# A change to a kernel

A Trainium2 kernel in raw Bass. Each change is traced through the code before it is run; then its result is given, and at the end why.

## The inputs

From the reference program:

~~~python
D_MODEL = 1024
BATCH = 1
SEQ = 512
DEPTH = 1
DEC_BATCH = 8
DEC_SEQ = 1
PAST_LEN = 1024
PAGE_SIZE = 128
HEAD_DIM = 64
POOL_WINDOWS = (2, 4, 8, 16)
POOL_WIDTH = D_MODEL // 4
POOL_GROUP = POOL_WIDTH // len(POOL_WINDOWS)
POOL_STATE = max(POOL_WINDOWS) - 1
NSA_WIDTH = D_MODEL // 2
NSA_HEADS = NSA_WIDTH // HEAD_DIM
NSA_KV_HEADS = 2
NSA_REP = NSA_HEADS // NSA_KV_HEADS
N_BRANCH = 3
CMP_BLOCK = 32
CMP_STRIDE = 16
CMP_HIDDEN = 2 * HEAD_DIM
SEL_BLOCK = 64
SEL_TOPK = 16
CMP_PER_SEL = SEL_BLOCK // CMP_STRIDE
WINDOW = 512
FORCE_BONUS = 1000.0
MEM_LEN = 256
MEM_WIDTH = D_MODEL - POOL_WIDTH - NSA_WIDTH
MEM_HEADS = 4
MEM_HEAD_DIM = MEM_WIDTH // MEM_HEADS
ROPE_DIM = HEAD_DIM // 4
ROPE_THETA = 500000.0
N_EXPERT_GROUPS = 4
EXPERTS_PER_GROUP = 8
TOP_K_INNER = 2
EXPERT_FF = 512
Q_BLOCK = 128
N_KV_SLOTS = 4
NSA_KV_WIDTH = N_BRANCH * 2 * NSA_KV_HEADS * HEAD_DIM
GATE_WIDTH = NSA_HEADS * N_BRANCH
EPS = 1e-6
~~~

The reference program's inputs, by name, type and shape:

~~~text
x_prompt: float32 [1, 512, 1024]
x_sample: float32 [8, 1, 1024]
cache_kv: float32 [1, 80, 128, 4, 2, 64]
cache_win: float32 [1, 8, 512, 2, 2, 64]
state_pool: float32 [1, 8, 15, 256]
cache_mem_kv: float32 [1, 8, 256, 2, 4, 64]
page_table: int32 [8, 8]
mem_prompt: float32 [1, 256, 1024]
g_attn: float32 [1, 1024]
w_in: float32 [1, 1024, 1816]
g_q: float32 [1, 64]
g_k: float32 [1, 3, 64]
pe_cmp: float32 [1, 2, 32, 64]
w_cmp1: float32 [1, 2, 2048, 128]
w_cmp2: float32 [1, 2, 128, 64]
w_pool: float32 [1, 4, 64, 64]
s_pool: float32 [1, 256]
g_mem: float32 [1, 1024]
w_mem_kv: float32 [1, 1024, 512]
g_mq: float32 [1, 64]
g_mk: float32 [1, 64]
g_mix: float32 [1, 1024]
w_out: float32 [1, 1024, 1024]
g_ffn: float32 [1, 1024]
w_router1: float32 [1, 1024, 4]
b_router1: float32 [1, 4]
w_router2: float32 [1, 1024, 4, 8]
b_router2: float32 [1, 4, 8]
w_gate: float32 [1, 4, 8, 1024, 512]
w_up: float32 [1, 4, 8, 1024, 512]
w_down: float32 [1, 4, 8, 512, 1024]
~~~

## The kernel

This version passes the check below. Parts that the changes do not touch are left out, as marked.

~~~python
from contextlib import ExitStack
import concourse.bass as bass
from concourse import mybir
F32 = mybir.dt.float32
BF16 = mybir.dt.bfloat16
I32 = mybir.dt.int32
U32 = mybir.dt.uint32
ALU = mybir.AluOpType
ACT = mybir.ActivationFunctionType
AX = mybir.AxisListType
P = 128
D = 1024
KD = D // P
T = 512
NB = 8
PAST = 1024
PAGE = 128
HD = 64
R, G = 4, 2
# ... lines 20 to 27 left out
TILES = T // P
ROWS = [P] * TILES + [NB]
NC_P = T // 16 - 1
NC_S = PAST // 16 - 1
NSEQ = NB + 1
N_ITEMS = 2 + TILES + 1
ORDER = [0, 1, NB] + list(range(2, NB))
HALVES = [(s, hf) for s in ORDER for hf in range(2 if s < NB else 1)]
KP = ORDER.index(NB)
U0, Q0, K0, M0, V0, G0 = 0, 256, 768, 1152, 1408, 1792
ZW = 1816
ZC = ZW // 4
NG = (V0 - Q0) // HD
# ... lines 41 to 44 left out
CAP = 64
NTOK = T + NB
# ... lines 47 to 49 left out
UNIT = KD * FF
# ... lines 51 to 71 left out
C_LAST = C_HALF + 1
# ... lines 73 to 79 stand in the diff
C_PST = C_BAND + 12 * P
C_PDG = C_PST + 4 * NB
BW = C_PDG + 4 * NB
def constants():
# ... lines 84 to 93 left out
    for t in range(5):
        pos = (t * P + i if t < TILES else np.full(P, PAST)).astype(np.float32)
# ... lines 96 to 99 left out
    for w, win in enumerate(WINDOWS):
# ... lines 101 to 103 left out
        before = ((tout + P - tin < win) & (tout + P - tin > 0)) / np.float32(win)
# ... lines 105 to 126 left out
    turn, at = rank // 16, rank % 16
# ... lines 128 to 136 left out
        self.eng, self.sem, self.n = eng, sem, 0
    def then(self, ins):
        self.n += 1
        ins.then_inc(self.sem, 1)
        self.eng.wait_ge(self.sem, self.n)
class Kernel:
    def __init__(self, nc, ins, outs):
        self.nc, self.ins, self.outs = nc, ins, outs
# ... lines 145 to 160 left out
    def c(self, at, n, rows=P):
        return self.consts[0:rows, at:at + n]
    def front_parts(self, sizes):
        parts, at = [], 0
# ... lines 165 to 189 left out
        at = 6 * ZW + D + n_items * NG + 2 * KD
# ... lines 191 to 193 left out
        S = lambda n: self.sem(n, st)
        ident_in, consts_in, gains_in, head_in = S("ident_in"), S("consts_in"), S("gains_in"), S("head_in")
        win_in, wmem_in = [S(f"win_in{j}") for j in range(4)], [S(f"wmem_in{j}") for j in range(2)]
        x_in = [S(f"x_in{j}") for j in range(len(xin))]
# ... lines 198 to 200 left out
        ms_ready, rms_ready, sq_ready, gms_ready, grms_ready, z_done, stored = (S(n) for n in (
            "ms_ready", "rms_ready", "sq_ready", "gms_ready", "grms_ready", "z_done", "stored"))
# ... lines 203 to 207 left out
        xs = [I["mem"][j * P:(j + 1) * P, :] for j in range(2)] + [I["x"][t * P:t * P + ROWS[t], :] for t in tile_of[first:]]
# ... lines 209 to 351 left out
            def root(t):
                act.wait_ge(ms_ready, t + 1)
                nc.scalar.activation(stat[0:rows[t], t, 2:3], stat[0:rows[t], t, 1:2], ACT.Sqrt).then_inc(rms_ready, 1)
# ... lines 355 to 475 left out
        S = lambda n: self.sem(n, st)
# ... lines 477 to 479 left out
        xk, KsT, KwT, KmT, gxk, _, xv, gxv, _, Q, Qm, w2, w2pad, imp, scb, sst, kTn, gat, g64, hbias, zb, _, winK, memK = self.front_parts(
            (3072, 1024, 512, 512, NG3, 182, 3072, NG3, 290, NB * 72, 2 * NB * 36, 128, 256, 96, 64, 16, 16, 24, 3, 2, 256, 35, 1024, 1024))
# ... lines 482 to 506 left out
        ps, z = self.ps, self.z
        sel0, win0, misc, hid, cmp_ = ps[:, 0:2, :], ps[:, 2, :], ps[:, 3, :], ps[:, 6, :], ps[:, 7, :]
        kcT, vc = self.kcT, self.vc
        smp = TILES
        units = {s: 8 if s < NB else 2 for s in ORDER}
# ... lines 512 to 537 left out
            def out(s):
                for u in range(1, units[s], 2):
                    dve.wait_ge(turned, first[s] + u + 1)
                    if u < 4:
                        dst = XT[u % 2][:, slot_of[s], :, :, 32 * (u // 2):32 * (u // 2) + 32]
                        src = ps[:, 5, :].rearrange("p (g m r) -> p g r m", g=G, r=8)
                    else:
                        dst = KsT[:, 512:1024] if u == 5 else KmT[:, :, :].rearrange("p a n -> p (a n)")
                        src = ps[:, 5, :]
                    nc.vector.tensor_copy(dst, src).then_inc(out_d, 1)
# ... lines 548 to 587 left out
            def peak(j, rows, src, mark):
                ch.then(nc.vector.tensor_reduce(sst[0:rows, j, 0:1], src, AX.X, ALU.max))
                ch.then(nc.vector.tensor_scalar(sst[0:rows, j, 1:2], sst[0:rows, j, 0:1], -SCALE, None, ALU.mult))
                marks[mark] = ch.n
# ... lines 592 to 728 left out
            def out(s):
                for u in range(0, units[s], 2):
                    act.wait_ge(turned, first[s] + u + 1)
                    if u < 4:
                        dst = XT[u % 2][:, slot_of[s], :, :, 32 * (u // 2):32 * (u // 2) + 32]
                        src = ps[:, 4, :].rearrange("p (g m r) -> p g r m", g=G, r=8)
                    else:
                        dst, src = KsT[:, 0:512] if u == 4 else KwT[:, :], ps[:, 4, :]
                    nc.scalar.copy(dst, src).then_inc(out_a, 1)
                if s + 2 < NB:
                    act.wait_ge(turned, first[s] + 8)
                    self.load_new_keys(act, s + 2)
# ... lines 741 to 833 left out
            def score(s, part):
                q = Q[:, 64 * s:64 * s + 64]
                if part == 0:
                    if s == 0:
                        pe.wait_ge(q_ready, 1)
                    pe.wait_ge(out_a, (first[s] + 8) // 2)
                    pe.wait_ge(out_d, (first[s] + 8) // 2)
                    nc.tensor.matmul(sel0[0:64, 0, :], q, KsT[:, 0:512], **add)
                    nc.tensor.matmul(win0[64:128, :], q, KwT[:, :], **add)
                elif part == 1:
                    nc.tensor.matmul(sel0[0:64, 1, :], q, KsT[:, 512:1024], **add)
                elif part == 2:
                    for a in range(2):
                        nc.tensor.matmul(misc[64:96, 128:384], Qm[:, a, 32 * s:32 * s + 32], KmT[:, a, :], **add)
                else:
                    for a in range(2):
                        ins = nc.tensor.matmul(misc[0:64, 64 + a:65 + a], q, kTn[:, a, s:s + 1], **add)
                    ins.then_inc(scored, 1)
# ... lines 852 to 983 left out
        (area, mT, mz, mkT, rms, state, w_pool, cols, w_router, gate, stt, sq, xin) = self.front_parts(
            (4 * D, KD * NTOK, 1024, 512, 256, 256, 128, 10, KD * 36, TILES * 24, 6 * 32, 8, 2 * D))
        self.area, self.late_room = area, mT
        self.mT = mT.rearrange("p (k n) -> p k n", k=KD)
# ... lines 988 to 991 left out
        self.state, self.cols = state, cols
# ... lines 993 to 997 left out
        self.w_out, self.rows_g, self.bands = w[:, 0:8192].rearrange("p (k n) -> p k n", k=KD), w[:, 8192:8192 + ROW], w[:, 8192 + ROW:8192 + ROW + BW]
        self.sqT = w[:, 8192 + ROW + BW:8192 + ROW + BW + D].rearrange("p (k n) -> p k n", k=KD)
        self.bands_in, self.mix_consts_in, self.cols_in, self.wout_in = (self.sem(n, self.stack) for n in ("bands_in", "mix_consts_in", "cols_in", "wout_in"))
        self.x4_in = [self.sem(f"x4_in{j}", self.stack) for j in range(TILES + 1)]
        self.rows4 = [self.xin4[:, 0, :], self.xin4[:, 1, :], self.xg[:, 0, :], self.xg[:, 1, :], self.bands[:, 0:D]]
    def kept(self):
        keep, NT = self.spare[:, HALF:], TILES + 1
        one, total, rank, pw, row = (keep[:, sum(KEEP[:j]):sum(KEEP[:j + 1])] for j in range(5))
        return one.rearrange("p (t k e) -> p t k e", t=NT, k=2), total, rank, pw.rearrange("p (t k) -> p t k", t=NT), row
    def load_mix(self, sp):
# ... lines 1008 to 1013 left out
        for i in range(2):
            sp.dma_start(self.rows4[i], I["x"][OUT_ORDER[i] * P:OUT_ORDER[i] * P + P, :]).then_inc(self.x4_in[i], 16)
        sp.dma_start(self.rows_g, I["mix_rows"][D:].partition_broadcast(P)).then_inc(self.wout_in, 16)
        for j in range(2):
            sp.dma_start(self.w_out[:, 4 * j:4 * j + 4, :], I["w_out"].rearrange("(k p) n -> p k n", k=KD)[:, 4 * j:4 * j + 4, :]).then_inc(self.wout_in, 16)
        sp.dma_start(self.w_router, I["w_router"].rearrange("(p k) n -> p k n", k=KD)).then_inc(self.wout_in, 16)
    def attend(self):
        nc, I, O = self.nc, self.ins, self.outs
        st = ExitStack()
        S = lambda n: self.sem(n, st)
        ps, z = self.ps, self.z
# ... lines 1025 to 1027 left out
        mT, mz, mkT, gate, stt, rms, cols, sqT = self.mT, self.mz, self.mkT, self.gate, self.stt, self.rms, self.cols, self.sqT
        probS = self.w_a[:, 0:8192].rearrange("p (b j n) -> p b j n", b=2, j=2)
        probM = self.w_a[:, 8192:10240].rearrange("p (b j n) -> p b j n", b=2, j=2)
        probC = self.w_a[:, 10240:10752].rearrange("p (b j n) -> p b j n", b=2, j=2)
# ... lines 1032 to 1038 stand in the diff
        (mz_in, gclamp, gexp, steps, turned, out_a, out_d) = (S(n) for n in (
            "mz_in", "gate_clamped", "gate_exp", "attend_dve", "qk_turned", "qk_out_a", "qk_out_d"))
        (scores, peaks, exps, factors, weighed, weighed_d, p_turned, p_turned_d, pT_a, pT_d, valued, o_out) = (S(n) for n in (
# ... lines 1042 to 1049 stand in the diff
        for a in range(2):
# ... lines 1051 to 1053 left out
        pre.append(([mz[:, j, 128 * a:128 * a + 128] for a in range(2) for j in range(2)], mkT[:, :, :].rearrange("p a n -> p (a n)")))
# ... lines 1055 to 1080 stand in the diff
        def view(a, u):
            n, w, s = shape(u)
            return a[:, :, 0:n * s].rearrange("p j (n s) -> p j n s", n=n)[:, :, :, 0:w]
        def prob(u):
            t, kind, rs = units[u]
            n, w, s = shape(u)
            if kind == "cmp":
                return view(probC[:, t % 2, :, :], u)
# ... lines 1089 to 1094 stand in the diff
                sp.dma_start(mz[:, j, :], O["mem_p"][j * P:(j + 1) * P, :]).then_inc(mz_in, 16)
# ... lines 1096 to 1117 stand in the diff
                    pe.wait_ge(mz_in, 32)
# ... lines 1119 to 1123 left out
            def score(u):
                t, kind, rs = units[u]
# ... lines 1126 to 1130 left out
                if kind == "cmp":
                    for r in range(R):
                        for g in range(G):
                            hs = slice(64 * g, 64 * g + 64)
                            ins = nc.tensor.matmul(ps[:, b + g, 32 * r:32 * r + NC_P], qT[hs, r, q], self.kcT[hs, KP, 0:NC_P], start=True, stop=True)
                            last[g] = ins
                elif kind == "mem":
                    for h in range(MH):
                        hs = slice(64 * (h % 2), 64 * (h % 2) + 64)
# ... lines 1140 to 1142 left out
                else:
                    w = (t + 1) * P
                    for i, r in enumerate(rs):
                        for g in range(G):
                            hs = slice(64 * g, 64 * g + 64)
                            ins = nc.tensor.matmul(ps[:, b + g, w * i:w * i + w], qT[hs, r, q], kT[hs, int(kind == "win"), 0:w], start=True, stop=True)
# ... lines 1149 to 1151 left out
            def turn(v):
                t, kind, k = values[v]
                w = (t + 1) * P
                for j in (1, 0):
# ... lines 1156 to 1164 left out
                            ins = nc.tensor.transpose(ps[:, 4 + j, 128 * c:128 * c + 128], probS[:, int(kind == "win"), j, w * c + 128 * k:w * c + 128 * k + 128], ident)
                    ins.then_inc(p_turned_d if j else p_turned, 1)
            def value(v):
                t, kind, k = values[v]
# ... lines 1169 to 1185 stand in the diff
                        ins = nc.tensor.matmul(ps[hs, 6, :], self.vc[0:NC_P, KP, hs], pT[0:NC_P, v % 2, j, :], start=True, stop=False, skip_group_check=True)
                    elif kind == "mem":
                        for hp in range(2):
                            h = 2 * hp + j
                            for m in range(2):
                                c = 128 * (2 * hp + m)
                                ins = nc.tensor.matmul(ps[hs, 7, 128 * hp:128 * hp + 128], mz[:, m, 256 + 64 * h:320 + 64 * h], pT[:, v % 2, j, c:c + 128],
# ... lines 1193 to 1200 stand in the diff
                for w in range(4):
                    rows = slice(64 * (w % 2), 64 * (w % 2) + 64)
# ... lines 1203 to 1218 left out
            def pool_ssq():
                pe.wait_ge(y_squared, 2)
# ... lines 1221 to 1226 stand in the diff
                    out = ps[64 * (w % 2):64 * (w % 2) + 64, 7, half + NB * (w // 2):half + NB * (w // 2) + NB]
                    nc.tensor.matmul(out, state[0:n, 64 * w:64 * w + 64], bands[0:n, C_PST + NB * w:C_PST + NB * w + NB], start=True, stop=False, skip_group_check=True)
                    nc.tensor.matmul(out, z[0:NB, TILES, U0 + 64 * w:U0 + 64 * w + 64], bands[0:NB, C_PDG + NB * w:C_PDG + NB * w + NB], start=False, stop=True, skip_group_check=True)
                for c in range(6):
                    ins = nc.tensor.transpose(ps[:, 7, half + 32 + NB * c:half + 32 + NB * c + NB], self.o_s[:, P * c:P * c + P], self.consts[0:NB, C_ID:C_ID + NB])
                ins.then_inc(s_in_psum, 1)
            def sample_y():
                pe.wait_ge(rs_out, 1)
                for a in range(2):
                    for b in range(2):
                        rows = slice(64 * b, 64 * b + 64)
# ... lines 1238 to 1246 stand in the diff
                            ins = nc.tensor.matmul(ps[:, 7, half + 96 + NB * i:half + 96 + NB * i + NB], ones, sqT[:, k, 0:NB], start=(k == k0), stop=(k == k1 - 1), skip_group_check=True)
                else:
                    for i, (k0, k1) in enumerate(((2, 6), (6, 8))):
                        for k in range(k0, k1):
                            ins = nc.tensor.matmul(ps[:, 7, half + P * i:half + P * i + P], ones, sqT[:, k, :], start=(k == k0), stop=(k == k1 - 1), skip_group_check=True)
                ins.then_inc(ssq_in_psum, 1)
            pe.wait_ge(out_a, PRE_A)
            pe.wait_ge(out_d, PRE_D)
# ... lines 1255 to 1262 stand in the diff
                    for u in issued(v):
# ... lines 1264 to 1278 stand in the diff
            for n in range(1, len(pre), 2):
# ... lines 1280 to 1288 left out
            def peak(u):
                t, kind = units[u][0:2]
# ... lines 1291 to 1316 left out
            def factor(u):
# ... lines 1318 to 1329 left out
                if kind == "mem":
                    nc.vector.reciprocal(f, total).then_inc(factors, 1)
# ... lines 1332 to 1340 left out
                else:
                    nc.vector.tensor_tensor(pr, pr, f[:, n:2 * n].unsqueeze(2).broadcast_to([P, n, w]), ALU.mult).then_inc(weighed_d, 1)
# ... lines 1343 to 1363 stand in the diff
                else:
# ... lines 1365 to 1378 stand in the diff
                dve.wait_ge(p_turned_d, v + 1)
                if v >= 2:
                    dve.wait_ge(valued, v - 1)
                nc.vector.tensor_copy(pT[0:rows, v % 2, 1, :], ps[0:rows, 5, :]).then_inc(pT_d, 1)
            peak(0)
            peak(1)
# ... lines 1385 to 1413 stand in the diff
            for n in range(0, len(pre), 2):
                act.wait_ge(turned, n + 1)
                nc.scalar.activation(pre[n][1], ps[:, 4, :], ACT.Copy, scale=-SCALE if n in queries else 1.0).then_inc(out_a, 1)
            def exp(u):
                t, kind = units[u][0:2]
                b = 2 * (u % 2)
                act.wait_ge(peaks, u + 1)
                if u in before_u:
                    act.wait_ge(p_turned, before_u[u] + 1)
                pr, sc = prob(u), view(ps[:, b:b + 2, :], u)
                if kind == "cmp":
                    for j in range(2):
                        ins = nc.scalar.activation(pr[:, j, :, :], pr[:, j, :, :], ACT.Exp, scale=-1.0)
                else:
                    n = shape(u)[0]
                    for i in range(2 * n):
                        ins = nc.scalar.activation(pr[:, i // n, i % n, :], sc[:, i // n, i % n, :], ACT.Exp, bias=stt[:, u % 6, 0, i:i + 1],
                                                   scale=-1.0, accum_out=stt[:, u % 6, 2, i:i + 1])
                ins.then_inc(exps, 1)
            def weigh(u):
                n = shape(u)[0]
                act.wait_ge(factors, u + 1)
                pr = prob(u)[:, 0, :, :]
                for i in range(n):
                    ins = nc.scalar.activation(pr[:, i, :], pr[:, i, :], ACT.Copy, scale=stt[:, u % 6, 3, i:i + 1])
                ins.then_inc(weighed, 1)
            def take(v):
                kind = values[v][1]
                rows = NC_P if kind == "cmp" else P
                act.wait_ge(p_turned, v + 1)
# ... lines 1444 to 1466 stand in the diff
                    exp(u)
# ... lines 1468 to 1488 stand in the diff
        st = ExitStack()
        S = lambda n: self.sem(n, st)
        ps = self.ps
# ... lines 1492 to 1498 stand in the diff
        spread = self.sqT.rearrange("p k n -> p (k n)")
        room, at = self.front[:, 4 * D + KD * NTOK:], 0
# ... lines 1501 to 1504 left out
        prod, hot_tok, hot_w = (a.rearrange("p (t k e) -> p t k e", t=NT, k=2) for a in (prod, hot_tok, hot_w))
# ... lines 1506 to 1512 stand in the diff
        (steps, cleared, h_in_psum, hms, hroot, hn_ready, hT_in_psum, hT_ready, l_in_psum,
# ... lines 1514 to 1516 left out
        def sync(sp):
            sp.wait_ge(valued, NV)
            for i in range(2, NT):
                t = OUT_ORDER[i]
                sp.dma_start(xin[i][0:ROWS[t], :], I["x"][t * P:t * P + ROWS[t], :]).then_inc(x_in[i], 16)
            between = [(6, 7), (0, 1), (2,), (10,), (3,)]
# ... lines 1523 to 1529 stand in the diff
                    sp.wait_ge(h_in_psum, hcount[i])
# ... lines 1531 to 1543 left out
        def gpsimd(pool):
            pool.wait_ge(valued, NV)
# ... lines 1546 to 1553 left out
        def tensor(pe, last_ssq):
            ident = lambda n: self.consts[0:n, C_ID:C_ID + n]
# ... lines 1556 to 1566 stand in the diff
                        for k in range(KD):
                            ins = nc.tensor.matmul(ps[0:r, b + a, :], m[:, k, :], w_out[:, k, 512 * a:512 * a + 512], start=(k == 0), stop=(k == KD - 1))
                    ins.then_inc(h_in_psum, 1)
                else:
                    for k in range(KD):
                        for a in range(4):
                            ins = nc.tensor.matmul(ps[32 * a:32 * a + r, b, 0:256], m[:, k, :], w_out[:, k, 256 * a:256 * a + 256], start=(k == 0), stop=(k == KD - 1))
                            if k == KD - 1:
                                ins.then_inc(h_in_psum, 1)
            def turn_hn(i):
                r = ROWS[OUT_ORDER[i]]
                if i < NT - 1:
                    pe.wait_ge(hn_ready, i + 1)
                else:
                    pe.wait_ge(hg_ready, 1)
                if i >= 1:
                    pe.wait_ge(hT_ready, i)
                for k in range(KD):
                    ins = nc.tensor.transpose(ps[:, 4 + k // 4, 128 * (k % 4):128 * (k % 4) + r], hn[0:r, i % 2, k:D:KD], ident(r))
                ins.then_inc(hT_in_psum, 1)
            def router(i):
                r = ROWS[OUT_ORDER[i]]
                pe.wait_ge(hT_ready, i + 1)
                if i >= 2:
                    pe.wait_ge(l_out, i - 1)
                for k in range(KD):
                    ins = nc.tensor.matmul(ps[0:r, 6 + i % 2, 0:36], hT[:, i % 2, k, 0:r], w_router[:, k, :], start=(k == 0), stop=(k == KD - 1))
                ins.then_inc(l_in_psum, 1)
# ... lines 1595 to 1614 stand in the diff
# ... lines 1615 to 1635 left out
        def scalar(act):
# ... lines 1637 to 1642 left out
            for i, t in enumerate(OUT_ORDER):
                r = ROWS[t]
                if t == TILES:
                    act.wait_ge(h_in_psum, hcount[i])
# ... lines 1647 to 1653 left out
# ... lines 1654 to 1660 stand in the diff
# ... lines 1661 to 1668 left out
# ... lines 1669 to 1685 stand in the diff
                ch.then(nc.vector.reciprocal(sq[0:r, 3:4], sq[0:r, 1:2]))
                nc.vector.scalar_tensor_tensor(hn[0:r, i % 2, :], h[i][0:r, :], sq[0:r, 3:4], gf[0:r, :], ALU.mult, ALU.mult).then_inc(hn_ready, 1)
            def weigh_last():
                i, rows = NT - 1, hn[:, (NT - 1) % 2, :]
                dve.wait_ge(x_in[i], 16)
                dve.wait_ge(stored[i % 2], 32 * (i // 2))
                for a in range(2):
                    half = slice(512 * a, 512 * a + 512)
                    dve.wait_ge(h_in_psum, hcount[i] - 1 + a)
# ... lines 1695 to 1705 left out
            def logits(i):
                t = OUT_ORDER[i]
                dve.wait_ge(l_in_psum, i + 1)
                if i == NT - 1:
# ... lines 1710 to 1721 stand in the diff
            logits(NT - 1)
# ... lines 1723 to 1809 left out
    def load_unit(self, sp, u, parts=(0, 1)):
# ... lines 1811 to 1823 left out
    def experts(self):
        nc, I, O = self.nc, self.ins, self.outs
        st = ExitStack()
        S = lambda n: self.sem(n, st)
        ps, xg, xg_in, unit_in = self.ps, self.xg, self.xg_in, self.unit_in
        FH = FF // 2
        _, _, xT, gc, hh, yb = self.front_parts((UNIT, UNIT, 4 * KD * CAP, 2 * FH, 2 * FH, D))
# ... lines 1831 to 1846 left out
        NT = TILES + 1
# ... lines 1848 to 2112 left out
            self.w_a = sb("w_a", [P, 3 * KD * FF])
# ... lines 2114 to 2120 left out
            self.ps = self.stack.enter_context(nc.psum_tensor("ps", [P, 8, 512], F32))
# ... lines 2122 to 2192 left out
    ins = {k: nc.dram_tensor(f"in_{k}", v.shape, mybir.dt.from_np(v.dtype), kind="ExternalInput").ap() for k, v in arrays.items()}
# ... lines 2194 to 2202 left out
~~~

## The check

Each version is built for the chip and then run in the instruction-level simulator with its race detector on. The run must end, and the outputs must be finite and agree with the reference within bounds. A version can fail by a data race, a semaphore race, a deadlock, NaN or inf, wrong values, a read of memory that it has not written, or a refusal by the build. The simulator fills memory that was never written with NaN and refuses most reads of bytes that still belong to an earlier tile.

## Change 1, to the kernel above

~~~diff
--- before.py
+++ after.py
@@ -73,7 +73,8 @@
 C_SLOT = C_LAST + 1
 CW = C_SLOT + CAP
 FAR = 2048
-OUT_ORDER = [0, 1, TILES, 2, 3]
+TURN = [3, 2, 1, 0]
+OUT_ORDER = TURN[0:2] + [TILES] + TURN[2:]
 ROUTE = [(TILES + 1) * n for n in (36, 72, NEXP, 2 * NEXP, 2 * NEXP, 2 * NEXP, 2 * CAP)]
 KEEP = [2 * (TILES + 1) * NEXP, NEXP, 2 * (TILES + 1), 2 * (TILES + 1), NEXP]
 C_BAND = 0
@@ -1032,7 +1033,7 @@
         rT = self.w_a[:, 10752:10752 + 2 * NTOK].rearrange("p (a n) -> p a n", a=2)
         pT = self.xg.rearrange("p u (j n) -> p u j n", j=2)
         bands, state, w_pool = self.bands, self.state, self.w_pool
-        rows_p = self.w_a[:, 7680:8192]
+        rows_p = z[:, 0, Q0:Q0 + T]
         spare = self.w_a[:, 10752 + 2 * NTOK:]
         rms_of = [spare[:, 0:96], rms, state.rearrange("p (j n) -> p j n", j=2), spare[:, 96:352].rearrange("p (j n) -> p j n", j=2), rms]
         ident, ones = self.c(C_ID, P), self.c(C_ONE, P)
@@ -1042,8 +1043,8 @@
             "scores", "peaks", "exps", "factors", "weighed", "weighed_d", "p_turned", "p_turned_d", "pT_a", "pT_d", "valued", "o_out"))
         (r_in_psum, rT_a, rT_d, y_in_psum, y_out, y_squared, s_in_psum, os_out, rs_out, ys_in_psum, ys_out) = (S(n) for n in (
             "r_in_psum", "rT_a", "rT_d", "y_in_psum", "y_out", "y_squared", "s_in_psum", "os_out", "rs_out", "ys_in_psum", "ys_out"))
-        (squared, ssq_in_psum, ms_ready, root_ready, normed) = (S(n) for n in (
-            "squared", "ssq_in_psum", "ms_ready", "root_ready", "normed"))
+        (squared, ssq_in_psum, ms_ready, root_ready, inverted, scaled, normed, piece_in_psum, piece_out, gained) = (S(n) for n in (
+            "squared", "ssq_in_psum", "ms_ready", "root_ready", "inverted", "scaled", "normed", "piece_in_psum", "piece_out", "gained"))
         pre = []
         for r in range(R):
             pre.append(([z[:, t, Q0 + 128 * r:Q0 + 128 * r + 128] for t in range(TILES)], qT[:, r, :]))
@@ -1055,26 +1056,45 @@
         queries = (0, 1, 2, 3, 6, 7)
         PRE_A, PRE_D = (len(pre) + 1) // 2, len(pre) // 2
         fit = [4, 2, 1, 1]
-        units = [(t, kind, rs) for t in range(TILES)
+        units = [(t, kind, rs) for t in TURN
                  for kind, rs in [("cmp", range(R))] + [("sel", range(r, r + fit[t])) for r in range(0, R, fit[t])]
                  + [("mem", range(R))] + [("win", range(r, r + fit[t])) for r in range(0, R, fit[t])]]
         NU = len(units)
-        values = [(t, kind, k) for t in range(TILES) for kind in ("cmp", "sel", "mem", "win") for k in range(t + 1 if kind in ("sel", "win") else 1)]
+        values = [(t, kind, k) for t in TURN for kind in ("cmp", "sel", "mem", "win") for k in range(t + 1 if kind in ("sel", "win") else 1)]
         NV = len(values)
         need = [max(u for u in range(NU) if units[u][0:2] == values[v][0:2]) for v in range(NV)]
         last_of = {values[v][0:2]: v for v in range(NV)}
-        end_of = [last_of[t, "win"] for t in range(TILES)]
+        end_of = [last_of[t, "win"] for t in TURN]
+        pos = [TURN.index(t) for t in range(TILES)]
         ahead = []
-        for t in range(TILES):
-            base, n, more, k = units.index((t, "cmp", range(R))), R // fit[t], R // fit[t + 1] + 1 if t + 1 < TILES else 0, t + 2
+        for p, t in enumerate(TURN):
+            base, n, more, k = units.index((t, "cmp", range(R))), R // fit[t], R // fit[TURN[p + 1]] + 1 if p + 1 < TILES else 0, t + 2
             ahead += [base + n + 1 - ((n + 1) * -p // k) for p in range(k)]
             ahead += [base + 2 * n + 2 - (more * -p // k) for p in range(k)]
         ahead.append(NU)
-        self.attend_sems = (valued, p_turned, o_out, normed, NV)
+        self.attend_sems = (valued, p_turned, o_out, scaled, normed, NV)
         issued = lambda v: range(ahead[v], ahead[v + 1])
-        before_u = {u: last_of[(t - (1 if kind in ("sel", "win") else 2), kind)] for u, (t, kind, _) in enumerate(units) if t >= (1 if kind in ("sel", "win") else 2)}
-        after_end = lambda n, v, tiles=range(TILES - 1): [t for t in tiles if end_of[t] + n == v]
+        back = lambda kind: 1 if kind in ("sel", "win") else 2
+        before_u = {u: last_of[(TURN[pos[t] - back(kind)], kind)] for u, (t, kind, _) in enumerate(units) if pos[t] >= back(kind)}
         half = 256
+        misc_at = {"ssq1": 12, "turn": 13, "y": 14, (0, 0): 16, (0, 1): 17, "ssq0": 18, (0, 2): 19, "ssq2": 20, (0, 3): 21,
+                   (1, 0): 24, (1, 1): 25, "ssq3": 26, (1, 2): 27, (1, 3): 28}
+        misc = list(misc_at)
+        misc_before = lambda v: sum(at < v for at in misc_at.values())
+        misc_in = lambda v: [m for m in misc if misc_at[m] == v]
+        ended = lambda v: sum(e < v for e in end_of)
+        squares = (1, 0, 2, 3, 4)
+        pieces = [m for m in misc if m not in ("turn", "y", "ssq0", "ssq1", "ssq2", "ssq3")]
+        def misc_read(eng, n):
+            use = misc[n - 1] if n else None
+            if use == "turn":
+                eng.wait_ge(os_out, 1)
+            elif use == "y":
+                eng.wait_ge(ys_out, 1)
+            elif use in pieces:
+                eng.wait_ge(piece_out, pieces.index(use) + 1)
+            elif use:
+                eng.wait_ge(ms_ready, squares.index(int(use[3])) + 2)
         def shape(u):
             t, kind, rs = units[u]
             return {"cmp": (4, NC_P, 32), "mem": (2, MEM, MEM)}.get(kind, (len(rs), (t + 1) * P, (t + 1) * P))
@@ -1089,6 +1109,13 @@
             if kind == "mem":
                 return view(probM[:, t % 2, :, :], u)
             return probS[:, int(kind == "win"), :, rs[0] * w:(rs[0] + n) * w].rearrange("p j (n s) -> p j n s", n=n)
+        def scaling(a, k):
+            if a == 0:
+                i = 0 if k < 2 else 1 if k < 6 else 2
+                return mT[:, k, T:NTOK], rms_of[0][:, 32 * i:32 * i + NB]
+            t = TURN[a - 1]
+            q = slice(t * P, t * P + P)
+            return mT[:, k, q], rows_p[:, q] if k < 2 else rms_of[a][:, 0 if k < 6 else 1, :]
         def sync(sp):
             sp.dma_start(self.bands, I["bands"]).then_inc(self.bands_in, 16)
             for j in range(2):
@@ -1096,22 +1123,38 @@
             self.load_mix(sp)
         def gpsimd(pool):
             def square(a):
-                pool.wait_ge(ssq_in_psum, a + 1)
+                pool.wait_ge(ssq_in_psum, squares.index(a) + 1)
                 if a == 0:
                     pool.wait_ge(os_out, 1)
                     pool.wait_ge(ys_out, 1)
                     nc.gpsimd.tensor_tensor(sqT[:, :, 0:NB], mT[:, :, T:NTOK], mT[:, :, T:NTOK], ALU.mult).then_inc(squared, 1)
                 else:
-                    t = a - 1
-                    pool.wait_ge(o_out, t + 1)
+                    t = TURN[a - 1]
+                    pool.wait_ge(o_out, a)
                     m = mT[:, 2:KD, t * P:t * P + P]
                     nc.gpsimd.tensor_tensor(sqT[:, 2:KD, :], m, m, ALU.mult).then_inc(squared, 1)
-            for v in range(NV):
-                if v == 5:
-                    square(0)
-                for t in after_end(2, v):
-                    square(t + 1)
-            square(TILES)
+            def scale(a, n):
+                pool.wait_ge(self.cols_in, 32)
+                q = slice(T, NTOK) if a == 0 else slice(TURN[a - 1] * P, TURN[a - 1] * P + P)
+                w = NB if a == 0 else P
+                m = mT[:, :, q]
+                nc.gpsimd.tensor_tensor(m, m, cols[:, 0:KD].unsqueeze(2).broadcast_to([P, KD, w]), ALU.mult).then_inc(gained, 1)
+                pool.wait_ge(inverted, n)
+                pool.wait_ge(gained, n)
+                for k0, k1 in ((0, 2), (2, 6), (6, 8)):
+                    by = scaling(a, k0)[1].unsqueeze(1).broadcast_to([P, k1 - k0, w])
+                    ins = nc.gpsimd.tensor_tensor(m[:, k0:k1, :], m[:, k0:k1, :], by, ALU.mult)
+                ins.then_inc(scaled, 1)
+            square(1)
+            pool.wait_ge(squared, 1)
+            scale(1, 1)
+            square(0)
+            square(2)
+            pool.wait_ge(squared, 3)
+            scale(0, 2)
+            scale(2, 3)
+            square(3)
+            square(4)
         def tensor(pe):
             for n, (srcs, _) in enumerate(pre):
                 if n == len(pre) - 1:
@@ -1169,17 +1212,13 @@
                 pe.wait_ge(pT_a, v + 1)
                 pe.wait_ge(pT_d, v + 1)
                 if kind == "cmp":
-                    if t == 0:
+                    if pos[t] == 0:
                         pe.wait_ge(ms_ready, 1)
                         pe.wait_ge(y_squared, 2)
                     else:
-                        pe.wait_ge(o_out, t)
+                        pe.wait_ge(o_out, pos[t])
                 if kind == "mem":
-                    if t == 0:
-                        pe.wait_ge(rs_out, 1)
-                        pe.wait_ge(os_out, 1)
-                    else:
-                        pe.wait_ge(ms_ready, t + 2)
+                    misc_read(pe, misc_before(v + 1))
                 for j in range(2):
                     hs = slice(64 * j, 64 * j + 64)
                     if kind == "cmp":
@@ -1193,8 +1232,12 @@
                                                        start=(m == 0), stop=(m == 1), skip_group_check=True)
                     else:
                         V = V0 + 128 * (1 if kind == "sel" else 2) + 64 * j
-                        ins = nc.tensor.matmul(ps[hs, 6, :], z[:, k, V:V + 64], pT[:, v % 2, j, :], start=False, stop=(v == end_of[t]), skip_group_check=True)
+                        ins = nc.tensor.matmul(ps[hs, 6, :], z[:, k, V:V + 64], pT[:, v % 2, j, :], start=False, stop=(v in end_of), skip_group_check=True)
                 ins.then_inc(valued, 1)
+            def misc_free(use):
+                misc_read(pe, misc.index(use))
+                if ended(misc_at[use]):
+                    pe.wait_ge(o_out, ended(misc_at[use]))
             def windows():
                 pe.wait_ge(self.bands_in, 16)
                 band = lambda w, j, n=P: bands[:, C_BAND + (3 * w + j) * P:C_BAND + (3 * w + j) * P + n]
@@ -1221,6 +1264,14 @@
                 for a in range(2):
                     ins = nc.tensor.matmul(ps[:, 6, :], ones, sqT[:, 4 * a:4 * a + 4, :].rearrange("p k n -> p (k n)"), start=(a == 0), stop=(a == 1))
                 ins.then_inc(ssq_in_psum, 1)
+            def piece(i, c):
+                t = OUT_ORDER[i]
+                if i == 0:
+                    pe.wait_ge(self.wout_in, 64)
+                pe.wait_ge(scaled, 2 * i + 1)
+                for k in range(KD):
+                    ins = nc.tensor.matmul(ps[:, 7, half:2 * half], mT[:, k, t * P:t * P + P], self.w_out[:, k, half * c:half * c + half], start=(k == 0), stop=(k == KD - 1))
+                ins.then_inc(piece_in_psum, 1)
             def sample_turn():
                 n = NB * STATE
                 for w in range(4):
@@ -1238,9 +1289,7 @@
                         ins = nc.tensor.matmul(ps[rows, 7, half + 16 + NB * a:half + 16 + NB * a + NB], w_pool[rows, a, :], rT[rows, a, T:NTOK], start=True, stop=True, skip_group_check=True)
                 ins.then_inc(ys_in_psum, 1)
             def ssq(a):
-                pe.wait_ge(squared, a + 1)
-                if a >= 1:
-                    pe.wait_ge(ms_ready, a + 1)
+                pe.wait_ge(squared, squares.index(a) + 1)
                 if a == 0:
                     for i, (k0, k1) in enumerate(((0, 2), (2, 6), (6, 8))):
                         for k in range(k0, k1):
@@ -1255,8 +1304,11 @@
             score(0)
             score(1)
             windows()
+            score(2)
             pool_proj()
+            score(3)
             pool_ssq()
+            score(4)
             for v in range(NV + 1):
                 if v < NV:
                     turn(v)
@@ -1264,15 +1316,21 @@
                         score(u)
                 if v >= 1:
                     value(v - 1)
-                if v == 1:
-                    sample_turn()
-                if v == 3:
-                    sample_y()
-                if v == 5:
-                    ssq(0)
-                for t in after_end(3, v):
-                    ssq(t + 1)
-            return lambda: ssq(TILES)
+                for use in misc_in(v):
+                    misc_free(use)
+                    if use == "turn":
+                        sample_turn()
+                    elif use == "y":
+                        sample_y()
+                    elif use in pieces:
+                        piece(*use)
+                    else:
+                        ssq(int(use[3]))
+            def last_ssq():
+                misc_read(pe, len(misc))
+                pe.wait_ge(o_out, TILES)
+                ssq(TILES)
+            return last_ssq
         def vector(dve):
             ch = Chain(dve, steps)
             nc.vector.tensor_scalar(gate[:, :, :], z[:, 0:TILES, G0:G0 + 24], -80.0, None, ALU.max).then_inc(gclamp, 1)
@@ -1343,21 +1401,14 @@
             def pool_ms():
                 dve.wait_ge(ssq_in_psum, 1)
                 nc.vector.tensor_scalar(rows_p, ps[:, 6, :], 1.0 / 256, EPS, ALU.mult, ALU.add).then_inc(ms_ready, 1)
-            def pool_scale():
-                dve.wait_ge(root_ready, 1)
-                ch.then(nc.vector.reciprocal(rows_p, rows_p))
-                for a in range(2):
-                    m = mT[:, a, 0:T]
-                    ins = nc.vector.scalar_tensor_tensor(m, m, cols[:, a:a + 1], rows_p, ALU.mult, ALU.mult)
-                ins.then_inc(normed, 1)
             def sample_raw():
                 dve.wait_ge(s_in_psum, 1)
                 nc.vector.tensor_copy(rT[:, :, T:NTOK], ps[:, 7, half:half + 2 * NB].rearrange("p (a n) -> p a n", a=2)).then_inc(rs_out, 1)
                 nc.vector.tensor_copy(mT[:, 2:KD, T:NTOK], ps[:, 7, half + 32:half + 32 + 6 * NB].rearrange("p (k n) -> p k n", k=6)).then_inc(os_out, 1)
             def ms(a):
-                dve.wait_ge(ssq_in_psum, a + 2)
+                dve.wait_ge(ssq_in_psum, squares.index(a) + 2)
                 if a == 4:
-                    dve.wait_ge(normed, 2)
+                    dve.wait_ge(scaled, 1)
                 if a == 0:
                     for i, n in enumerate((256, 512, 256)):
                         ins = nc.vector.tensor_scalar(rms_of[0][:, 32 * i:32 * i + NB], ps[:, 7, half + 96 + NB * i:half + 96 + NB * i + NB], 1.0 / n, EPS, ALU.mult, ALU.add)
@@ -1365,14 +1416,33 @@
                     for i, n in enumerate((512, 256)):
                         ins = nc.vector.tensor_scalar(rms_of[a][:, i, :], ps[:, 7, half + P * i:half + P * i + P], 1.0 / n, EPS, ALU.mult, ALU.add)
                 ins.then_inc(ms_ready, 1)
+            def invert(a):
+                dve.wait_ge(root_ready, squares.index(a) + 2)
+                ins = nc.vector.reciprocal(rms_of[a], rms_of[a])
+                if a >= 1:
+                    q = slice(TURN[a - 1] * P, TURN[a - 1] * P + P)
+                    ins = nc.vector.reciprocal(rows_p[:, q], rows_p[:, q])
+                return ins
             def scale(a):
-                dve.wait_ge(root_ready, a + 2)
-                ch.then(nc.vector.reciprocal(rms_of[a], rms_of[a]))
-                for k in range(0 if a == 0 else 2, KD):
-                    i = 0 if k < 2 else 1 if k < 6 else 2
-                    m = mT[:, k, T:NTOK] if a == 0 else mT[:, k, (a - 1) * P:a * P]
-                    ins = nc.vector.scalar_tensor_tensor(m, m, cols[:, k:k + 1], rms_of[0][:, 32 * i:32 * i + NB] if a == 0 else rms_of[a][:, i - 1, :], ALU.mult, ALU.mult)
+                ch.then(invert(a))
+                for k in range(KD):
+                    m, by = scaling(a, k)
+                    ins = nc.vector.scalar_tensor_tensor(m, m, cols[:, k:k + 1], by, ALU.mult, ALU.mult)
                 ins.then_inc(normed, 1)
+            def take_piece(i, c):
+                at = slice(half * c, half * c + half)
+                if c == 0:
+                    dve.wait_ge(self.x4_in[i], 16)
+                dve.wait_ge(piece_in_psum, 4 * i + c + 1)
+                nc.vector.tensor_tensor(self.rows4[i][:, at], ps[:, 7, half:2 * half], self.rows4[i][:, at], ALU.add).then_inc(piece_out, 1)
+            def take_misc(v):
+                for use in misc_in(v):
+                    if use == "turn":
+                        sample_raw()
+                    elif use in pieces:
+                        take_piece(*use)
+                    elif use != "y":
+                        ms(int(use[3]))
             def take(v):
                 kind = values[v][1]
                 rows = NC_P if kind == "cmp" else P
@@ -1385,29 +1455,32 @@
             factor(0)
             dve.wait_ge(r_in_psum, 2)
             nc.vector.tensor_copy(rT[:, 1, 0:T], ps[:, 7, :]).then_inc(rT_d, 1)
+            peak(2)
+            factor(1)
+            peak(3)
+            factor(2)
             pool_ms()
+            peak(4)
+            factor(3)
             for v in range(NV):
-                if v == 6:
-                    ms(0)
-                for t in after_end(4, v):
-                    ms(t + 1)
+                take_misc(v - 1)
                 take(v)
                 for u in issued(v):
                     peak(u)
                     factor(u - 1)
                     if u == NU - 1:
                         factor(u)
-                if v == 2:
-                    sample_raw()
-                if v == 9:
-                    dve.wait_ge(self.cols_in, 32)
-                    pool_scale()
-                if v == 14:
-                    scale(1)
-            scale(2)
-            scale(0)
+                if v == 15:
+                    invert(1).then_inc(inverted, 1)
+                if v == 23:
+                    invert(0).then_inc(inverted, 1)
+                    invert(2).then_inc(inverted, 1)
+            take_misc(NV - 1)
+            take_misc(NV)
+            dve.wait_ge(self.cols_in, 32)
+            scale(3)
             ms(TILES)
-            return (lambda: scale(3)), (lambda: scale(TILES))
+            return lambda: scale(TILES)
         def scalar(act):
             act.wait_ge(gclamp, 1)
             nc.scalar.activation(gate[:, :, :], gate[:, :, :], ACT.Exp, scale=-1.0).then_inc(gexp, 1)
@@ -1444,23 +1517,31 @@
                 if v >= 2:
                     act.wait_ge(valued, v - 1)
                 nc.scalar.copy(pT[0:rows, v % 2, 0, :], ps[0:rows, 4, :]).then_inc(pT_a, 1)
-            def out(t):
-                act.wait_ge(valued, end_of[t] + 1)
+            def out(p):
+                t = TURN[p]
+                act.wait_ge(valued, end_of[p] + 1)
+                misc_read(act, misc_before(end_of[p] + 1))
                 nc.scalar.copy(mT[:, 2:6, t * P:t * P + P], ps[:, 6, :].rearrange("p (k n) -> p k n", k=4))
                 nc.scalar.copy(mT[:, 6:8, t * P:t * P + P], ps[:, 7, 0:256].rearrange("p (k n) -> p k n", k=2)).then_inc(o_out, 1)
             def root(a):
-                act.wait_ge(ms_ready, a + 2)
+                act.wait_ge(ms_ready, squares.index(a) + 2)
                 nc.scalar.activation(rms_of[a], rms_of[a], ACT.Sqrt).then_inc(root_ready, 1)
             exp(0)
             exp(1)
             weigh(0)
             act.wait_ge(r_in_psum, 1)
             nc.scalar.copy(rT[:, 0, 0:T], ps[:, 6, :]).then_inc(rT_a, 1)
+            exp(2)
+            weigh(1)
             act.wait_ge(self.cols_in, 32)
             for a in range(2):
                 act.wait_ge(y_in_psum, a + 1)
                 nc.scalar.activation(mT[:, a, 0:T], ps[:, 6 + a, :], ACT.Copy, scale=cols[:, KD + a:KD + a + 1]).then_inc(y_out, 1)
                 nc.scalar.activation(sqT[:, 4 * a:4 * a + 4, :].rearrange("p k n -> p (k n)"), ps[:, 6 + a, :], ACT.Square, scale=cols[:, KD + a:KD + a + 1]).then_inc(y_squared, 1)
+            exp(3)
+            weigh(2)
+            exp(4)
+            weigh(3)
             for v in range(NV):
                 take(v)
                 for u in issued(v):
@@ -1468,21 +1549,24 @@
                     weigh(u - 1)
                     if u == NU - 1:
                         weigh(u)
-                if v == 4:
+                if "y" in misc_in(v - 1):
                     act.wait_ge(ys_in_psum, 1)
                     for a in range(2):
                         ins = nc.scalar.activation(mT[:, a, T:NTOK], ps[:, 7, half + 16 + NB * a:half + 16 + NB * a + NB], ACT.Copy, scale=cols[:, KD + a:KD + a + 1])
                     ins.then_inc(ys_out, 1)
-                for t in after_end(1, v):
-                    out(t)
-                if v == 8:
+                for p in range(TILES - 1):
+                    if end_of[p] + 1 == v:
+                        out(p)
+                if v == 14:
                     act.wait_ge(ms_ready, 1)
                     nc.scalar.activation(rows_p, rows_p, ACT.Sqrt).then_inc(root_ready, 1)
+                    root(1)
+                if v == 22:
                     root(0)
-                    root(1)
+                    root(2)
+            root(3)
             out(TILES - 1)
-            for a in range(2, TILES + 1):
-                root(a)
+            root(4)
         return st, (sync, gpsimd, vector, scalar, tensor)
     def mix(self):
         nc, I, O = self.nc, self.ins, self.outs
@@ -1492,7 +1576,7 @@
         NT = TILES + 1
         mT, w_out, w_router, rows_g = self.mT, self.w_out, self.w_router, self.rows_g
         wout_in, x_in = self.wout_in, self.x4_in
-        valued, p_turned, o_out, normed, NV = self.attend_sems
+        valued, p_turned, o_out, scaled, normed, NV = self.attend_sems
         h = xin = self.rows4
         hn = self.area[:, 0:2 * D].rearrange("p (j n) -> p j n", j=2)
         hT = self.area[:, 2 * D:4 * D].rearrange("p (j k t) -> p j k t", j=2, k=KD)
@@ -1506,7 +1590,7 @@
         slot_hot = slot_hot.rearrange("p (n s) -> p n s", s=CAP)
         one, total, rank, pw, row = self.kept()
         sq = self.sq
-        hcount = [sum(4 if t == TILES else 1 + (t == OUT_ORDER[-1]) for t in OUT_ORDER[:i + 1]) for i in range(NT)]
+        hcount = [sum(4 if t == TILES else 1 + (t == OUT_ORDER[-1]) for t in OUT_ORDER[2:i + 1]) for i in range(NT)]
         stored = [S(f"h_stored{j}") for j in range(2)]
         names = ("mix_dve", "cleared", "h_in_psum", "hms", "hroot", "hn_ready", "hT_in_psum", "hT_ready", "l_in_psum",
                  "l_out", "lclear", "lexp", "hg_ready", "pair_ready", "cnt_in_psum", "tot_in_psum", "h_read", "h_copied", "hot_ready", "hot_w_ready", "table_in_psum", "w_table_in_psum", "table_ready")
@@ -1523,7 +1607,8 @@
             for i, t in enumerate(OUT_ORDER):
                 r = ROWS[t]
                 if i == 2:
-                    sp.wait_ge(normed, TILES + 1)
+                    sp.wait_ge(scaled, 3)
+                    sp.wait_ge(normed, 1)
                 if i == 3:
                     sp.wait_ge(stored[1], 32)
                 if i == NT - 1:
@@ -1556,11 +1641,12 @@
             def out_proj(i, cols=(0, 1)):
                 t = OUT_ORDER[i]
                 r, b = ROWS[t], 2 * (i % 2)
-                pe.wait_ge(normed, i + 2)
-                if i == 0:
-                    pe.wait_ge(wout_in, 64)
-                if i >= 2:
-                    pe.wait_ge(h_read, i - 1)
+                if t == TILES:
+                    pe.wait_ge(scaled, 2)
+                else:
+                    pe.wait_ge(normed, i - 2)
+                if i >= 4:
+                    pe.wait_ge(h_read, i - 3)
                 m = mT[:, :, t * P:t * P + r]
                 if t < TILES:
                     for a in cols:
@@ -1595,20 +1681,20 @@
             def stay_awake(n):
                 for _ in range(n):
                     nc.tensor.matmul(ps[:, 3, :], self.c(C_ONE, P), self.consts[:, 0:512], start=True, stop=True)
-            out_proj(0)
+            out_proj(2)
             last_ssq()
-            pe.wait_ge(o_out, TILES)
-            for i in range(1, NT - 1):
-                out_proj(i)
-                if i >= 2:
-                    router(i - 2)
-                turn_hn(i - 1)
-            out_proj(NT - 1, (0,))
-            router(NT - 3)
-            turn_hn(NT - 2)
-            out_proj(NT - 1, (1,))
-            router(NT - 2)
-            turn_hn(NT - 1)
+            out_proj(3)
+            turn_hn(0)
+            router(0)
+            turn_hn(1)
+            out_proj(4, (0,))
+            router(1)
+            turn_hn(2)
+            router(2)
+            turn_hn(3)
+            out_proj(4, (1,))
+            router(3)
+            turn_hn(4)
             stay_awake(1)
             router(NT - 1)
             stay_awake(6)
@@ -1654,7 +1740,7 @@
             route(NT - 1)
             act.wait_ge(lclear, 1)
             nc.scalar.activation(ro[:, :, 0:5], ro[:, :, 0:5], ACT.Exp).then_inc(lexp, 1)
-        def vector(dve, late_scales):
+        def vector(dve, last_scale):
             ch = Chain(dve, steps)
             dve.wait_ge(cleared, 2)
             dve.wait_ge(wout_in, 64)
@@ -1669,17 +1755,21 @@
             def norm_h(i):
                 t = OUT_ORDER[i]
                 r, b = ROWS[t], 2 * (i % 2)
-                dve.wait_ge(h_in_psum, hcount[i])
-                dve.wait_ge(x_in[i], 16)
+                if i >= 2:
+                    dve.wait_ge(h_in_psum, hcount[i])
+                    dve.wait_ge(x_in[i], 16)
                 if i >= 2:
                     dve.wait_ge(stored[i % 2], 32 * (i // 2))
-                if t < TILES:
+                if i < 2:
+                    pass
+                elif t < TILES:
                     nc.vector.tensor_tensor(h[i][0:r, :].rearrange("p (a n) -> p a n", a=2), ps[0:r, b:b + 2, :],
                                             xin[i][0:r, :].rearrange("p (a n) -> p a n", a=2), ALU.add).then_inc(h_read, 1)
                 else:
                     dve.wait_ge(h_copied, 1)
                     nc.vector.tensor_tensor(h[i][0:r, :], spread[0:r, :], xin[i][0:r, :], ALU.add).then_inc(h_read, 1)
-                dve.wait_ge(h_read, i + 1)
+                if i >= 2:
+                    dve.wait_ge(h_read, i - 1)
                 ch.then(nc.vector.tensor_tensor_reduce(hn[0:r, i % 2, :], h[i][0:r, :], h[i][0:r, :], 1.0, 0.0, ALU.mult, ALU.add, sq[0:r, 2:3]))
                 nc.vector.tensor_scalar(sq[0:r, 0:1], sq[0:r, 2:3], 1.0 / D, EPS, ALU.mult, ALU.add).then_inc(hms, 1)
                 dve.wait_ge(hroot, i + 1)
@@ -1710,12 +1800,14 @@
                     nc.vector.scalar_tensor_tensor(lg[:, t, :], ps[:, 6 + i % 2, 0:36], sq[:, 3:4], br, ALU.mult, ALU.add).then_inc(l_out, 1)
                     return
                 nc.vector.tensor_tensor(lg[0:ROWS[t], t, :], ps[0:ROWS[t], 6 + i % 2, 0:36], br[0:ROWS[t], :], ALU.add).then_inc(l_out, 1)
-            for i in range(NT - 1):
-                norm_h(i)
-                if i < 2:
-                    late_scales[i]()
-                if i >= 1:
-                    logits(i - 1)
+            norm_h(0)
+            last_scale()
+            norm_h(1)
+            norm_h(2)
+            logits(0)
+            norm_h(3)
+            logits(1)
+            logits(2)
             weigh_last()
             logits(NT - 2)
             scale_last()
~~~

### Trace

**1. Hunks in order.**
- TURN=[3,2,1,0], OUT_ORDER=[3,2,4,1,0].
- `rows_p` moves from w_a to `z[:, 0, 256:768]`.
- New semaphores: inverted, scaled, piece_in_psum, piece_out, gained.
- units, values, ahead, before_u and the misc schedule on bank 7 columns 256:512 are rewritten.
- `scaling` is added, and GpSimd gains `scale`.
- PE gets a five-score prelude and `piece`.
- DVE gets `invert`, `take_piece` and a new order. ACT roots and `out` are moved.
- mix: the two first tiles skip out_proj, hcount is shortened, SP waits on scaled 3 and normed 1, and PE and DVE are reordered.

**2. Lists.** Units per tile are 10, 10, 6, 4, so NU=30. Values are 10, 8, 6, 4, so NV=28 and end_of=[9,17,23,27]. The comprehension's p does not disturb the outer p. ahead is 5..9, 10..14; then 15,17,18,19, 20..23; then 23,24,25, 26,27,28; then 28,29,30,30; then 30. The first entry, 5, matches the prelude scores 0..4.

**3. Does every turn find its probabilities weighed?** weigh lags by one unit. v=1 needs unit 4, and issued(0)={5} weighs 4. v=11 needs 14, with 15 weighed. v=19 needs 22, with 22 weighed. v=22 needs 25, with 25 weighed. v=25 needs 27, with 27 weighed. v=26 needs 28, and unit 29 in issued(25) weighs both. The tightest cases are met exactly.

**4. Prob buffer reuse.** exp(11) is issued at v=6 and waits for turn 4. exp(16) at v=10 waits for 9. exp(21) at v=15 waits for 13. exp(24) at v=19 waits for 17. exp(27) at v=22 waits for 20. exp(29) at v=25 waits for 23. Every awaited turn is already issued, so there is no cycle. cmp and mem alternate t%2 under TURN and look two places back.

**5. Can the prelude lock?** PE runs score 0, 1, windows, score 2, pool_proj, score 3, pool_ssq, score 4. DVE reaches the rT copy after factor(0). ACT copies rT before exp(2), so pool_proj gets both halves. ACT's squares follow weigh(1), which needs factor(1), which follows peak(2). score(2) is already queued ahead of pool_proj. pool_ms then gets its sum. The chain moves.

**6. Bank 7.** Value 5 has no misc before it. For value 14, misc_before(15)=3, so PE waits ys_out; `misc_free("y")` had waited os_out, and "turn" had waited ms_ready 2. out(1) waits piece_out 2; out(2) waits 4; out(3) waits 7. Piece (1,3) at 28 waits o_out 4, and out(3) needs only (1,2), which `take_misc(NV - 1)` takes first. last_ssq waits piece_out 8 and o_out 4. DVE and ACT reads never meet a PE write or each other there.

**7. Bank 6.** The first cmp value waits ms_ready 1 and y_squared 2; later ones wait o_out pos. misc's `start=True` touches only bank 7, where the mem groups are contiguous pairs, so no open sum loses its bits.

**8. Squares counts.** The order is (1,0,2,3,4), and the ssq iterations 12, 18, 20, 26, last agree. ms_ready runs 1 for pool, then 2..6. root(1) at v=14 needs 2, given at DVE 13. root(2) at v=22 needs 4, given at DVE 21. root(3) needs 5, given at DVE 27. invert waits 2, 3, 4 in turn, and ACT raises them in that order. sqT is rewritten only after ssq_in_psum 1, 2, 3, 4, 5.

**9. GpSimd scale.** All operands are SBUF, so the bar on PSUM for GpSimd is not met. Pieces of tile 2 at 24 wait scaled 3, fed by the inverts at DVE 23. `gained` separates the in-place multiplies. rms is reused by ms(4) after scaled 1. state becomes rms_of[2] long after sample_turn at 13.

**10. Pieces.** Four 256-column pieces cover 1024 columns; wout_in reaches 16·4=64. h[0] and h[1] are added in rows4, whose x loads follow OUT_ORDER. Does norm_h(0) read same-engine writes with no wait? ms(4) waits ssq_in_psum 6, and PE had waited piece_out 8 before it, so the adds are complete.

**11. rows_p in z.** It spans Q0..Q0+511, tile 0's queries only. Their transposes precede the scores, and pool_ms waits ssq_in_psum 1 from PE, so the write is ordered; K0=768 is not reached. The last reads are scale(3) and scale(4), after valued NV. SP in mix starts unit loads from `between = [(6, 7), ...]` once valued reaches NV. load_unit's destinations are left out, so a load into those z columns cannot be shown or excluded. This is the widest open place.

**12. SP at i=2.** Scaled 3 and normed 1 cover rms_of 0, 2 and 3, two of which live in w_a. scale(4) uses rms, in front, so leaving normed 2 out does not expose w_a.

**13. mix PE.** hcount is 0,0,4,5,7; increments are 4,1,1,1. out_proj(2) waits scaled 2, the sample scale. out_proj(3) waits normed 1, tile 1. out_proj(4) waits normed 2 and h_read 1, freeing bank 0. router(1) enters bank 7 after normed 2, hence after ms(4). router(2) waits l_out 1, from logits(0), which is queued before it is needed.

**14. hn slot 0.** norm_h(2) now precedes logits(0), yet writes `hn[0:r, 0, :]`, which turn_hn(0) reads. hcount[2] and stored do not cover that PE read. norm_h(2) also waits h_copied, raised by ACT on reaching i=2 of its loop. Whether ACT's i=0 and i=1 passes wait hT_in_psum first is in lines 1647-1653, left out. If they do, slots 0 and 1 are both covered; the printed lines fix neither way.

**15. Ends of mix.** weigh_last waits counts 6 and 7. PE reaches column 1 after turn_hn(3), whose hn_ready 4 comes from norm_h(3) earlier. No cycle appears.

**16. Weighing.** No printed line gives a certain fault. The riskiest new accesses are the late reads of `rows_p` in z and the hn rewrite. For the rewrite the candidate closing line is `dve.wait_ge(h_copied, 1)`; for the first write of rows_p it is `dve.wait_ge(ssq_in_psum, 1)`. The counters agree throughout, so a pass is forecast, with a data race as the main alternative.

Verdict before the run: it passes the check (chance of passing: 60 in 100).

### Result

The version passed the check.

## Why change 1 passed

A near version produced NaN or inf:

~~~text
NonfiniteError: w_a has 16750 nonfinite elements, 51.116943359375%
~~~

From that version to this one:

~~~diff
--- before.py
+++ after.py
@@ -1034,5 +1034,5 @@
         pT = self.xg.rearrange("p u (j n) -> p u j n", j=2)
         bands, state, w_pool = self.bands, self.state, self.w_pool
-        rows_p = self.w_a[:, 7680:8192]
+        rows_p = z[:, 0, Q0:Q0 + T]
         spare = self.w_a[:, 10752 + 2 * NTOK:]
         rms_of = [spare[:, 0:96], rms, state.rearrange("p (j n) -> p j n", j=2), spare[:, 96:352].rearrange("p (j n) -> p j n", j=2), rms]
~~~

The easiest place to break is the home of `rows_p`, the pool branch's mean squares. In the near version it is `self.w_a[:, 7680:8192]`, inside `probS = self.w_a[:, 0:8192]`. Each (b, j) slot is 2048 wide, so "win", j=1 starts at 6144. `prob` puts head r=3 of tile 3 (w=512) at 1536:2048 of it, exactly 7680:8192. Tiles 0 to 2 end at 512, 1024 and 1536.

The old kernel was protected by order: tile 3 came last, and `pool_scale` at `v == 9` had used `rows_p` before that unit. With `TURN = [3, 2, 1, 0]`, `pool_ms` writes it before the loop, unit 9 (in `issued(4)`) overwrites it, then ACT takes Sqrt at `v == 14` and `invert(1)` the reciprocal at `v == 15`.

Likely, masked probabilities are 0, giving 1/0. The message fits: 16750 of 32768 is 51.117%, and 32768 = 128·2·128 is the broadcast operand of the GpSimd `scale` for k 0 and 1. That is 8375 distinct elements, close to the 8128 above a 128-square diagonal.

`rows_p = z[:, 0, Q0:Q0 + T]` prevents it. Columns 256:768 hold only tile 0's queries, already turned into `qT` before `pool_ms` passes `ssq_in_psum`. The rule, that a live value's bytes must not be another's destination, comes from the code; the message confirms it.

On a chip. No chip run of this version is shown, and a pass in the simulator leaves that open.

The trace in hindsight. The forecast was right. Step 11 decided it for the new place: queries already transposed, K0=768 not reached. It never looked at what the old place would meet, the tile 3 "win" probabilities at 7680:8192, so the reason for the move was missed.

Step 11 left the unit loads into z open, and step 14 left the rewrite of hn slot 0 open; both rested on left-out lines. The pass settles both for the simulator run only: no race or wrong value was met there. Step 14's account of ACT raising `h_copied` was partly a guess.

To carry over. When a change reverses the order of tiles, or keeps a value alive longer, recompute the column range of every buffer aliased with that value and list which tile writes those columns between its first write and its last read.
